# A change to a kernel

A Trainium2 kernel in Tile for eight cores. Each change is traced through the code before it is run; then its result is given, and at the end why.

## The inputs

From the reference program:

~~~python
D_MODEL = 1024
BATCH = 1
SEQ = 4096
DEPTH = 1
CHUNK = 64
N_MIXERS = 4
GROUP_WIDTH = D_MODEL // N_MIXERS
HEAD_DIM = 64
N_HEADS = GROUP_WIDTH // HEAD_DIM
RWKV_W_LORA = 64
RWKV_A_LORA = 64
RWKV_GN_EPS = 64e-5
POOL_WINDOWS = (2, 4, 8, 16)
POOL_GROUP = GROUP_WIDTH // len(POOL_WINDOWS)
MLSTM_CONV = 4
ROPE_BASE = 10000.0
D_PLE = 256
LN_EPS = 1e-5
HEAD_NORM_EPS = 1e-6
DEEPNORM_ALPHA = (2.0 * DEPTH) ** 0.25
DEEPNORM_BETA = (8.0 * DEPTH) ** -0.25
RWKV_SHIFT_COLS = 3 * GROUP_WIDTH + RWKV_W_LORA + RWKV_A_LORA
COL_SIZES = (RWKV_SHIFT_COLS, GROUP_WIDTH,
             GROUP_WIDTH, GROUP_WIDTH,
             2 * GROUP_WIDTH, GROUP_WIDTH, N_HEADS, N_HEADS,
             GROUP_WIDTH, GROUP_WIDTH,
             GROUP_WIDTH, GROUP_WIDTH, GROUP_WIDTH, GROUP_WIDTH)
N_COLS = sum(COL_SIZES)
kernel_name = "hymba_style_rwkv7_pool_mlstm_retnet_deepnorm"
_first_inputs = setup_float32
_narrow_inputs = setup_float32
~~~

The reference program's inputs, by name, type and shape, before any split over the cores:

~~~text
x: bfloat16 [1, 4096, 1024]
p: bfloat16 [1, 1, 4096, 256]
w_in: bfloat16 [1, 1024, 3976]
rw_mu: bfloat16 [1, 896]
rw_w0: bfloat16 [1, 256]
rw_w2: bfloat16 [1, 64, 256]
rw_a0: bfloat16 [1, 256]
rw_a2: bfloat16 [1, 64, 256]
rw_kk: bfloat16 [1, 256]
rw_ka: bfloat16 [1, 256]
rw_rk: bfloat16 [1, 256]
rw_ln_w: bfloat16 [1, 256]
rw_ln_b: bfloat16 [1, 256]
pl_w: bfloat16 [1, 4, 64, 64]
pl_scale: bfloat16 [1, 256]
ml_conv: bfloat16 [1, 4, 512]
ml_ib: bfloat16 [1, 4]
ml_fb: bfloat16 [1, 4]
ml_ln_w: bfloat16 [1, 256]
w_out: bfloat16 [1, 1024, 1024]
ple_w: bfloat16 [1, 256, 1024]
ple_gate: bfloat16 [1, 1024, 1024]
ln_g: bfloat16 [1, 1024]
ln_b: bfloat16 [1, 1024]
~~~

## The kernel

This version passes the check below. Parts that the changes do not touch are left out, as marked.

~~~python
import math
import ml_dtypes
import numpy as np
from concourse import bass, mybir
from concourse.libnrt import PhysicalAddress, get_dma_mask_from_physical, logical_to_physical_core_id
F32 = mybir.dt.float32
BF = mybir.dt.bfloat16
ACTF = mybir.ActivationFunctionType
ALU = mybir.AluOpType
AX = mybir.AxisListType
NPBF = ml_dtypes.bfloat16
NCORE = 8
S_LOC = 512
L = 64
NC_ = 8
ALPHA = 2.0 ** 0.25
LN32 = math.log(32.0)
C0 = 0.5 * math.exp(-0.5)
SEQAX = ("core_a", "core_b", "hbm")
O_RW, O_RWG, O_PLU, O_PLG, O_QK, O_MV, O_MO, O_MG = 0, 896, 1152, 1408, 1664, 2176, 2440, 2696
O_RQ, O_RK, O_RV, O_RG = 2952, 3208, 3464, 3720
def input_shard_spec():
    return {"p": (None, None, SEQAX, None)}
def _consts():
    P = 128
    idx = np.arange(P)
    hd = idx // 64
    same = (hd[:, None] == hd[None, :]).astype(np.float32)
    ident = np.eye(P, dtype=np.float32)
    cols = {}
    cols["ident"] = ident
    cols["jm"] = same / 64.0
    cols["jo"] = same
    cols["cm"] = ident - same / 64.0
    perm = np.zeros((P, P), np.float32)
    perm[idx ^ 1, idx] = 1.0
# ... lines 37 to 78 left out
    tri = (idx[:, None] <= idx[None, :]).astype(np.float32)
    cf = np.concatenate([ident, tri, np.ones((P, P), np.float32)], 1)
    pos = np.arange(4096, dtype=np.float64)
    inv = 10000.0 ** (-np.arange(0, 64, 2) / 64.0)
# ... lines 83 to 101 left out
    for c in range(NCORE):
        for ii in range(8):
            for p in range(2):
                if ii < c:
                    pc[c, :, ii * 2 + p] = g[2 * p + hd] ** (512.0 * (c - ii))
            pc[c, :, 16 + ii:48:8] = 0.0 if ii < c else -1e30
            pc[c, :, 48 + ii:80:8] = 1.0 if ii < c else 0.0
            pc[c, :, 80 + ii:112:8] = 0.0 if ii == 0 else 1.0
        pc[c, :, 112] = 0.0 if c == 0 else 1.0
        for p in range(2):
            w = win[2 * p + hd]
            pc[c, :, 113 + p] = 1.0 / w
            for tt in range(16):
                pc[c, :, 116 + p * 16 + tt] = w / np.minimum(tt + 1, w) if c == 0 else 1.0
    return off, cb, cf, rot.reshape(NCORE * P, 8 * 512).astype(NPBF), pc.reshape(NCORE * P, 160)
def kernel(tc, ins, outs):
    nc = tc.nc
    out = outs[0]
    off, cb_np, cf_np, rot_np, pc_np = _consts()
    cb_d = nc.inline_tensor(cb_np, name="cb")
    cf_d = nc.inline_tensor(cf_np, name="cf")
    rot_d = nc.inline_tensor(rot_np, name="rot")
    pc_d = nc.inline_tensor(pc_np, name="pcs")
    pid = nc.partition_id()
    V, A, G, T, SY = nc.vector, nc.scalar, nc.gpsimd, nc.tensor, nc.sync
    from contextlib import ExitStack
    ctx = ExitStack()
    cst = ctx.enter_context(tc.sbuf_pool(name="cst", bufs=1))
    wp = ctx.enter_context(tc.sbuf_pool(name="wp", bufs=3))
    wk = ctx.enter_context(tc.sbuf_pool(name="wk", bufs=1))
    tmp = ctx.enter_context(tc.sbuf_pool(name="tmp", bufs=2))
    ps = ctx.enter_context(tc.psum_pool(name="ps", bufs=4))
    alt = [0]
    def pst(dt=F32, tag="p"):
        if tag == "c":
            alt[0] ^= 1
            tag = "rn"[alt[0]]
        if tag == "f":
            alt[0] ^= 1
            tag = "pr"[alt[0]]
        n = 512 if dt == F32 else 1024
        return ps.tile([128, n], dt, name="ps_" + tag, tag=tag, bufs=2)
    stream = ["r"]
    FB, BB = {"r": 3, "g": 3}, {"r": 6, "g": 6, "p": 3}
    def fb(name, w=512):
        st_ = stream[0]
        return tmp.tile([128, 528], F32, name=name, tag="f" + st_, bufs=FB[st_])[:, 0:w]
    def bt_(name, w=512):
        st_ = stream[0]
        return tmp.tile([128, 516], BF, name=name, tag="b" + st_, bufs=BB[st_])[:, 0:w]
    def wkt(shape, dt, name, tag=None):
        return wk.tile(shape, dt, name=name, tag=tag or name)
    def xload(b, eng):
        t = tmp.tile([128, 1024], BF, name=f"xt{b}", tag="xt", bufs=4)
        eng.dma_start(out=t[:], in_=ins["x"][0, bass.ds(pid * 512 + b * 128, 128), :])
        return t
    cb = cst.tile([128, cb_np.shape[1]], BF, name="cbt")
    A.dma_start(out=cb[:, 0:128], in_=cb_d[:, 0:128])
    xts = [xload(b, SY) for b in range(4)]
    xh = tmp.tile([128, 1024], BF, name="xh", tag="xh", bufs=1)[0:16, :]
    SY.dma_start(out=xh[:], in_=ins["x"][0, bass.ds(((pid + 7) % 8) * 512 + 496, 16), :])
    pcs = cst.tile([128, 160], F32, name="pcst")
    A.dma_start(out=pcs[:], in_=pc_d[bass.ds(pid * 128, 128), :])
    win = ins["w_in"][0].rearrange("(k p) c -> p k c", p=128)
    def wload(src, c0, n, eng, name):
        big = n > 264
        t = wp.tile([128, 8, 512 if big else 264], BF, name="w_" + name, tag="w" if big else "ws", bufs=3 if big else 2)
        eng.dma_start(out=t[:, :, :n], in_=src[:, :, c0:c0 + n])
        return t
    wB = wload(win, 512, 384, SY, "B")
    wA = wload(win, 0, 512, SY, "A")
    SY.dma_start(out=cb[:, 128:], in_=cb_d[:, 128:])
    prow = cst.tile([48, 128], BF, name="prow")
    prows = [("rw_mu", 7), ("rw_w0", 2), ("rw_a0", 2), ("rw_kk", 2), ("rw_ka", 2), ("rw_rk", 2),
             ("rw_ln_w", 2), ("rw_ln_b", 2), ("pl_scale", 2), ("ml_ln_w", 2)]
    G.memset(prow[:], 0.0)
    po, r0 = {}, 0
    for nm, n in prows:
        G.dma_start(out=prow[r0:r0 + n, :], in_=ins[nm][0].rearrange("(r c) -> r c", c=128))
        po[nm] = r0
        r0 += n
    G.dma_start(out=prow[r0:r0 + 16, :], in_=ins["ml_conv"][0].rearrange("k (r c) -> (k r) c", c=128))
    po["conv"] = r0
    lora = cst.tile([128, 256], BF, name="lora")
    SY.dma_start(out=lora[0:64, :], in_=ins["rw_w2"][0])
    SY.dma_start(out=lora[64:128, :], in_=ins["rw_a2"][0])
    wC = wload(win, O_QK, 512, SY, "C")
    wD = wload(win, O_MV, 264, SY, "D")
    gb = cst.tile([128, 8], BF, name="gb")
    SY.dma_start(out=gb[:, 0:4], in_=ins["ml_ib"][0].partition_broadcast(128))
    SY.dma_start(out=gb[:, 4:8], in_=ins["ml_fb"][0].partition_broadcast(128))
    cf = cst.tile([128, 384], F32, name="cft")
    SY.dma_start(out=cf[:], in_=cf_d[:, :])
    wE = wload(win, O_RV, 256, SY, "E")
    rot = cst.tile([128, 8, 512], BF, name="rott")
    SY.dma_start(out=rot[:], in_=rot_d[bass.ds(pid * 128, 128), :].rearrange("p (a b) -> p a b", a=8))
    wF = wload(win, O_RQ, 512, SY, "F")
    plw = cst.tile([128, 2, 128], BF, name="plw")
    G.memset(plw[:], 0.0)
    for gi in range(4):
        o = (gi % 2) * 64
        SY.dma_start(out=plw[o:o + 64, gi // 2, o:o + 64], in_=ins["pl_w"][0, gi])
    def C(nm, a=0, b=None):
        o, n = off[nm]
        return cb[:, o + a:o + (n if b is None else b)]
    ident = C("ident")
    nf = pcs[:, 112:113]
    xT = cst.tile([128, 8, 528], BF, name="xT")
    ph = pst(BF)
    for k in range(8):
        T.transpose(ph[:, k * 16:k * 16 + 16], xh[:, k * 128:k * 128 + 128], ident[0:16, 0:16])
    V.tensor_scalar(xT[:, :, 0:16], ph[:, 0:128].rearrange("p (k c) -> p k c", k=8), nf, None, op0=ALU.mult)
    for b in range(4):
        pt = pst(BF)
        for k in range(8):
            T.transpose(pt[:, k * 128:k * 128 + 128], xts[b][:, k * 128:k * 128 + 128], ident)
        src = pt[:, :].rearrange("p (k c) -> p k c", k=8)
        dst = xT[:, :, 16 + b * 128:16 + b * 128 + 128]
        if b % 2 == 0:
            V.tensor_copy(dst, src)
        else:
            A.copy(dst, src)
    pp_ = pst(BF)
    T.transpose(pp_[:, 0:48], prow[:, :], ident[0:48, 0:48])
    pr = cst.tile([128, 48], F32, name="pr")
    V.tensor_copy(pr[:], pp_[:, 0:48])
    def PR(nm, i=0, n=1):
        return pr[:, po[nm] + i:po[nm] + i + n]
    dp = cst.tile([128, 32], F32, name="dp")
    V.tensor_scalar(dp[:, 0:7], PR("rw_mu", 0, 7), -1.0, 1.0, op0=ALU.mult, op1=ALU.add)
    V.tensor_scalar(dp[:, 7:9], PR("rw_w0", 0, 2), 0.5, None, op0=ALU.mult)
    V.tensor_scalar(dp[:, 9:11], PR("rw_a0", 0, 2), 0.5, None, op0=ALU.mult)
    V.tensor_scalar(dp[:, 11:13], PR("rw_ka", 0, 2), 0.5, None, op0=ALU.mult)
    V.tensor_scalar(dp[:, 13:15], PR("rw_ka", 0, 2), -0.5, 1.0, op0=ALU.mult, op1=ALU.add)
    V.tensor_scalar(dp[:, 15:17], PR("rw_kk", 0, 2), -1.0, None, op0=ALU.mult)
    V.memset(dp[:, 17:18], -LN32)
    for i, e in enumerate([1e-6, 4e-6, 64e-5, 4e-5]):
        V.memset(dp[:, 18 + i:19 + i], e)
    jrk = cst.tile([128, 2, 128], BF, name="jrk")
    for p in range(2):
        V.tensor_scalar(jrk[:, p, :], C("jo"), PR("rw_rk", p), None, op0=ALU.mult)
    fill = ["p"]
    def proj(w, c0, m=128):
        t = pst(tag=fill[0])
        for k in range(8):
            T.matmul(t[:m, :], lhsT=w[:, k, c0:c0 + m], rhs=xT[:, k, 16:528], start=(k == 0), stop=(k == 7))
        return t
    def halo(items):
        t = pst()
        for i, (w, c0) in enumerate(items):
            for k in range(8):
                T.matmul(t[:, i * 16:i * 16 + 16], lhsT=w[:, k, c0:c0 + 128], rhs=xT[:, k, 0:16],
                         start=(k == 0), stop=(k == 7))
        return t
    items = [(wA, 0), (wA, 128), (wA, 256), (wA, 384), (wB, 0), (wB, 128), (wB, 256)]
    hz = halo(items)
    tm0 = cst.tile([128, 7], F32, name="tm0")
    V.tensor_tensor(tm0[:].unsqueeze(2), hz[:, 0:112].rearrange("p (a b) -> p a b", a=7)[:, :, 15:16],
                    PR("rw_mu", 0, 7).unsqueeze(2), op=ALU.mult)
    zl = wk.tile([128, 8, 512], BF, name="zl")
    for j in [6, 2, 3, 0, 1, 4, 5]:
        z = proj(*items[j])
        tm = bt_("tm")
        V.tensor_copy(tm[:, 0:1], tm0[:, j:j + 1])
        A.activation(tm[:, 1:512], z[:, 0:511], ACTF.Identity, scale=PR("rw_mu", j))
        V.scalar_tensor_tensor(zl[:, j, :], z[:, :], dp[:, j:j + 1], tm, op0=ALU.mult, op1=ALU.add)
    twl = bt_("twl")[0:64, :]
    A.activation(twl[:], zl[0:64, 6, :], ACTF.Tanh)
    Ep = [wk.tile([128, 8, 65], BF, name=f"Ep{p}", tag=f"GS{p}") for p in range(2)]
    Em = [wk.tile([128, 512], BF, name=f"Em{p}", tag=f"YL{p}") for p in range(2)]
    BK = [wk.tile([128, 8, 3, 64], BF, name=f"BK{p}") for p in range(2)]
    AR = [wk.tile([128, 8, 2, 64], BF, name=f"AR{p}") for p in range(2)]
    bon = [wk.tile([128, 512], BF, name=f"bon{p}") for p in range(2)]
    Dsw = wk.tile([128, 2, 8], F32, name="Dsw")
    def c8(ap):
        return ap.rearrange("p (c t) -> p c t", c=8)
    tws = [[wk.tile([128, 512], F32, name=f"tw{p}{i}", tag=f"PB{p}{i}") for i in range(2)] for p in range(2)]
    for p in range(2):
        r_, k_, v_ = zl[:, p, :], zl[:, 2 + p, :], zl[:, 4 + p, :]
        uw = pst(tag="c")
        T.matmul(uw[:, :], lhsT=lora[0:64, p * 128:p * 128 + 128], rhs=twl[:, :], start=True, stop=True)
        ua = pst(tag="c")
        T.matmul(ua[:, :], lhsT=lora[64:128, p * 128:p * 128 + 128], rhs=zl[64:128, 6, :], start=True, stop=True)
        tw = tws[p][0]
        A.activation(tw[:], uw[:, :], ACTF.Tanh, bias=dp[:, 7 + p:8 + p], scale=0.5)
        ta = tws[p][1]
        A.activation(ta[:], ua[:, :], ACTF.Tanh, bias=dp[:, 9 + p:10 + p], scale=0.5)
    for p in range(2):
        r_, k_, v_ = zl[:, p, :], zl[:, 2 + p, :], zl[:, 4 + p, :]
        tw, ta = tws[p]
        tw1 = fb("tw1")
        V.tensor_scalar(tw1[:], tw[:], 1.0, None, op0=ALU.add)
        sc = fb("scn")
        V.tensor_tensor_scan(sc[:], C("reset"), tw1[:], 0.0, op0=ALU.mult, op1=ALU.add)
        G.memset(Ep[p][:, :, 0:1], 1.0)
        A.activation(Ep[p][:, :, 1:65], c8(sc[:]), ACTF.Exp, scale=-C0)
        A.activation(Em[p][:], sc[:], ACTF.Exp, scale=C0)
        V.tensor_copy(Dsw[0:64, p, :].unsqueeze(2), Ep[p][64:128, :, 64:65])
        V.tensor_copy(Dsw[64:128, p, :].unsqueeze(2), Ep[p][0:64, :, 64:65])
        na = bt_("na", 512)
        V.tensor_scalar(na[:], ta[:], -0.5, -0.5, op0=ALU.mult, op1=ALU.add)
        kg = bt_("kg", 512)
        V.tensor_scalar(kg[:], ta[:], dp[:, 11 + p:12 + p], dp[:, 13 + p:14 + p], op0=ALU.mult, op1=ALU.add)
        kp = bt_("kp", 512)
        V.tensor_tensor(kp[:], k_, kg[:], op=ALU.mult)
        sq = bt_("sq", 512)
        A.activation(sq[:], k_, ACTF.Square, scale=PR("rw_kk", p))
        ss = pst(tag="c")
        T.matmul(ss[:, :], lhsT=C("jo"), rhs=sq[:], start=True, stop=True)
        rn = fb("rn")
        V.tensor_scalar(rn, ss[:, :], 1e-24, None, op0=ALU.max)
# ... lines 313 to 327 left out
    SC_ = [wk.tile([128, 2080], BF, name=f"SC{p}")[:, 0:2048].rearrange("p (h c t) -> p h c t", h=2, c=8) for p in range(2)]
    SC = [[SC_[p][:, h] for h in range(2)] for p in range(2)]
    ZV = [[wk.tile([128, 8, 128], BF, name=f"ZV{p}{h}") for h in range(2)] for p in range(2)]
    BT_ = [wk.tile([128, 2, 8, 64], BF, name=f"BT{p}") for p in range(2)]
    BT = [[BT_[p][:, h] for h in range(2)] for p in range(2)]
    W_ = [wk.tile([128, 8, 128], BF, name=f"W{p}") for p in range(2)]
    PBt = [[wk.tile([128, 8, 128], BF, name=f"PB{p}{i}") for i in range(2)] for p in range(2)]
    QBt = [[wk.tile([128, 8, 128], BF, name=f"QB{p}{i}") for i in range(2)] for p in range(2)]
    RB = [[wk.tile([128, 8, 64], BF, name=f"RB{p}{i}") for i in range(2)] for p in range(2)]
    XX = [wk.tile([128, 9, 128], BF, name=f"XX{p}") for p in range(2)]
    HS = [slice(0, 64), slice(64, 128)]
    VC = [slice(0, 64), slice(64, 128)]
    KC = [slice(64, 128), slice(0, 64)]
# ... lines 341 to 348 left out
    flip = [0]
    def evac(dst, src):
        flip[0] += 1
        if flip[0] % 4:
            A.copy(dst, src)
        else:
            V.tensor_copy(dst, src)
    for p in range(2):
        for h in range(2):
# ... lines 358 to 375 left out
            for c in range(8):
                T.transpose(tv8[ks, c, :], zl[hs, 4 + p, c * 64:c * 64 + 64], ident[hs, hs])
            evac(ZV[p][h][ks, :, VC[h]], tv8[ks])
            ta_ = pst(BF, "c")
            ta8 = ta_[:, 0:512].rearrange("p (c t) -> p c t", c=8)
            for c in range(8):
                T.transpose(ta8[hs, c, :], AR[p][hs, c, 0, :], ident[hs, hs])
            evac(W_[p][hs, :, KC[h]], ta8[hs])
            tb = pst(BF, "c")
            tb8 = tb[:, 0:512].rearrange("p (c t) -> p c t", c=8)
            for c in range(8):
                T.transpose(tb8[:, c, :], BK[p][hs, c, h:h + 2, :], ident[hs, hs])
            evac(BT[p][h], tb8)
            t = pst(tag="c")
# ... lines 390 to 416 left out
    TT = [RB[p][1] for p in range(2)]
    MB = [wk.tile([128, 8, 128], BF, name=f"MB{p}", tag=f"PB{p}1") for p in range(2)]
    NN = [wk.tile([128, 8, 128], BF, name=f"NN{p}", tag=f"PB{p}0") for p in range(2)]
# ... lines 420 to 431 left out
            t = pst(tag="c")
            t8 = c8(t[:, :])
            for c in range(8):
                T.matmul(t8[ks, c, :], lhsT=ZV[p][h][hs, c, KC[h]], rhs=BT[p][h][hs, c, :], start=True, stop=True)
            V.tensor_tensor(MB[p][ks, :, ks], t8[ks], C("i64")[ks].unsqueeze(1).to_broadcast([64, 8, 64]), op=ALU.add)
        t = pst(tag="c")
        t8 = c8(t[:, :])
        for h in range(2):
            ks = HS[1 - h]
            for c in range(8):
                T.matmul(t8[ks, c, :], lhsT=BT[p][h][:, c, :], rhs=ZV[p][h][:, c, VC[h]], start=True, stop=True)
            V.tensor_tensor(NN[p][ks, :, VC[h]], t8[ks], Dsw[ks, p, :].unsqueeze(2).to_broadcast([64, 8, 64]), op=ALU.mult)
    for c in range(8):
        for p in range(2):
            t = pst(tag="c")
            T.matmul(t[:, 0:128], lhsT=MB[p][:, c, :], rhs=XX[p][:, c, :], start=True, stop=True)
            V.scalar_tensor_tensor(XX[p][:, c + 1, :], t[:, 0:128], Dsw[:, p, c:c + 1], NN[p][:, c, :], op0=ALU.mult, op1=ALU.add)
    PAY2 = wk.tile([128, 2, 192], BF, name="PAY2")
    G.memset(PAY2[:], 0.0)
    for p in range(2):
        for h in range(2):
            ks = HS[1 - h]
            t = pst(BF, "c")
            T.transpose(t[ks, 0:64], XX[p][ks, 8, KC[h]], ident[ks, ks])
            V.tensor_copy(PAY2[ks, p, ks], t[ks, 0:64])
            V.tensor_copy(PAY2[ks, p, 128:192], XX[p][ks, 8, VC[h]])
    RCV2 = cst.tile([128, 8, 384], BF, name="RCV2")
    groups = [list(range(8))]
    with tc.collective(replica_groups=groups, shared_outs=[RCV2[:]], sems=1, stream="x2") as cc:
        inc = cc.remote_dma_broadcast_einops(RCV2[:], PAY2[:].rearrange("p a b -> p (a b)"), remote_sem=cc.sems[0], repeat="R p f -> S p R f")
        cc.wait_inc(cc.sems[0], inc, acquire=[RCV2[:]])
    YR_ = [wk.tile([128, 2, 512], BF, name=f"YR{p}", tag=f"QB{p}0") for p in range(2)]
    YR = [[YR_[p][:, h] for h in range(2)] for p in range(2)]
    YL = [wk.tile([128, 512], BF, name=f"YL{p}") for p in range(2)]
    GS = [wk.tile([128, 8, 65], BF, name=f"GS{p}")[:].rearrange("p a b -> p (a b)")[:, 0:512] for p in range(2)]
    for p in range(2):
        for h in range(2):
            hs, ks = HS[h], HS[1 - h]
            t = pst(tag="c")
            t8 = c8(t[:, :])
            T.matmul(t8, lhsT=C("sha" if h == 0 else "shb"), rhs=AR[p][:, :, 1, :], start=True, stop=False, skip_group_check=True)
            for c in range(8):
                T.matmul(t8[:, c, :], lhsT=ZV[p][h][:, c, :], rhs=SC[p][h][:, c, 64:128], start=False, stop=(c == 7), skip_group_check=True)
            evac(YR[p][h], t[:, :])
            t = pst(tag="c")
            for c in range(8):
                T.matmul(t[:, c * 64:c * 64 + 64], lhsT=XX[p][ks, c, :], rhs=YR[p][h][ks, c * 64:c * 64 + 64], start=True, stop=True)
            V.tensor_tensor(YL[p][hs, :], t[hs, :], YR[p][h][hs, :], op=ALU.add)
            evac(GS[p][ks, :], t[ks, :])
    stream[0] = "g"
    hq = halo([(wC, 0), (wC, 128), (wC, 256), (wC, 384)])
    cq = wk.tile([128, 4, 512], BF, name="cq")
    for j in [2, 3, 0, 1]:
        zq = bt_("zq", 515)
        z = proj(wC, j * 128)
        V.tensor_copy(zq[:, 0:3], hq[:, j * 16 + 13:j * 16 + 16])
        A.copy(zq[:, 3:515], z[:, :])
        acc = None
        for tap in range(4):
            w_ap = pr[:, po["conv"] + tap * 4 + j:po["conv"] + tap * 4 + j + 1]
            src = zq[:, tap:tap + 512]
            nw = fb("cacc")
            if acc is None:
                A.activation(nw[:], src, ACTF.Identity, scale=w_ap)
            else:
                V.scalar_tensor_tensor(nw[:], src, w_ap, acc[:], op0=ALU.mult, op1=ALU.add)
            acc = nw
        th = bt_("th", 512)
        A.activation(th[:], acc[:], ACTF.Tanh, scale=0.5)
        V.scalar_tensor_tensor(cq[:, j, :], th[:], 1.0, acc[:], op0=ALU.add, op1=ALU.mult)
    rv = wk.tile([128, 4, 256], BF, name="rv")
    VL = wk.tile([128, 4, 4, 128], BF, name="VL")
    G.memset(VL[:], 1.0)
    gt = wk.tile([128, 4, 8], F32, name="gt")
    for b in range(4):
        t = pst()
        for k in range(8):
            T.matmul(t[:, 0:256], lhsT=xT[:, k, 16 + b * 128:144 + b * 128], rhs=wE[:, k, 0:256], start=(k == 0), stop=(k == 7))
        A.copy(rv[:, b, :], t[:, 0:256])
        t = pst()
        for k in range(8):
            T.matmul(t[:, 0:264], lhsT=xT[:, k, 16 + b * 128:144 + b * 128], rhs=wD[:, k, 0:264], start=(k == 0), stop=(k == 7))
        t2_ = t[:, 0:256].rearrange("p (a e d) -> p a e d", a=2, e=2)
        for e in range(2):
            A.copy(VL[:, b, :, :].rearrange("p (a e) d -> p a e d", e=2)[:, :, e, HS[e]], t2_[:, :, e, :])
        V.tensor_copy(gt[:, b, :], t[:, 256:264])
    gs = wk.tile([128, 16, 16], F32, name="gs")
    V.tensor_tensor(gt[:], gt[:], gb[:].unsqueeze(1).to_broadcast([128, 4, 8]), op=ALU.add)
    def g16(i, n=1):
        return gs[:, i, :].rearrange("p (b h) -> p b h", b=4)
    fr = gt[:, :, 4:8]
    V.tensor_scalar(g16(0), fr, 0.0, None, op0=ALU.min)
    V.scalar_tensor_tensor(g16(1), g16(0), 2.0, fr, op0=ALU.mult, op1=ALU.subtract)
    A.activation(g16(2), g16(1), ACTF.Exp)
    V.tensor_scalar(g16(2), g16(2), 1.0, None, op0=ALU.add)
    A.activation(g16(3), g16(2), ACTF.Ln)
    V.tensor_tensor(g16(4), g16(0), g16(3), op=ALU.subtract)
    t = pst(tag="m")
    T.matmul(t[:, 0:16], lhsT=cf[:, 128:256], rhs=gs[:, 4, :], start=True, stop=True)
    t2b = pst(tag="m")
    T.matmul(t2b[:, 0:16], lhsT=cf[:, 256:384], rhs=gs[:, 4, :], start=True, stop=True)
    V.tensor_copy(gs[:, 5, :], t2b[:, 0:16])
    V.memset(gs[:, 6, 0:4], 0.0)
    for b in range(3):
        V.tensor_tensor(gs[:, 6, 4 * b + 4:4 * b + 8], gs[:, 6, 4 * b:4 * b + 4], gs[:, 5, 4 * b:4 * b + 4], op=ALU.add)
    fseg = gs[:, 7, 0:4]
    V.tensor_tensor(fseg, gs[:, 6, 12:16], gs[:, 5, 12:16], op=ALU.add)
    V.tensor_tensor(gs[:, 8, :], t[:, 0:16], gs[:, 6, :], op=ALU.add)
    V.tensor_tensor(g16(9), gt[:, :, 0:4], g16(8), op=ALU.subtract)
    ta_ = pst(tag="m")
# ... lines 542 to 545 left out
    ar_ = wk.tile([4, 512], F32, name="ar_")
    br_ = wk.tile([4, 512], F32, name="br_")
    A.copy(ar_[:], ta_[0:4, :])
    A.copy(br_[:], tb_[0:4, :])
    Ml = wk.tile([4, 512], F32, name="Ml")
    V.tensor_tensor_scan(Ml[:], ar_[:], ar_[:], -3.0e38, op0=ALU.max, op1=ALU.max)
    dg = wk.tile([4, 8], F32, name="dg")
# ... lines 553 to 557 left out
    V.tensor_tensor(g16(11), g16(9), mend.unsqueeze(1).to_broadcast([128, 4, 4]), op=ALU.subtract)
# ... lines 559 to 561 left out
    rq = [wk.tile([128, 512], BF, name=f"rq{p}") for p in range(2)]
    rkk = [wk.tile([128, 512], BF, name=f"rk{p}") for p in range(2)]
    for i, (dst, p) in enumerate([(rkk, 0), (rkk, 1), (rq, 0), (rq, 1)]):
        isk = dst is rkk
        z = proj(wF, (256 if isk else 0) + p * 128)
        zb = bt_("zb", 512)
        A.copy(zb[:], z[:, :])
        sw = pst(tag="m")
        T.matmul(sw[:, :], lhsT=C("perm"), rhs=zb[:], start=True, stop=True)
        t1 = bt_("t1", 512)
        V.tensor_tensor(t1[:], zb[:], rot[:, (4 if isk else 0) + p, :], op=ALU.mult)
        t2 = bt_("t2", 512)
        V.tensor_tensor(t2[:], sw[:, :], rot[:, (6 if isk else 2) + p, :], op=ALU.mult)
        V.tensor_tensor(dst[p][:], t1[:], t2[:], op=ALU.add)
    KW = wk.tile([128, 6, 256], BF, name="KW", tag="BK0")[:, 0:4, :]
    KR = wk.tile([128, 6, 256], BF, name="KR", tag="BK1")[:, 0:4, :]
    t = pst(BF, "m")
    t4 = t[:, :].rearrange("p (b d) -> p b d", b=4)
    for b in range(4):
        for p in range(2):
            T.transpose(t4[:, b, p * 128:p * 128 + 128], cq[:, 2 + p, b * 128:b * 128 + 128], ident)
    V.tensor_tensor(KW.rearrange("p b (h d) -> p (b h) d", h=4), t[:, :].rearrange("p (e d) -> p e d", d=64),
                    wsg.unsqueeze(2).to_broadcast([128, 16, 64]), op=ALU.mult)
    t = pst(BF, "m")
    t4 = t[:, :].rearrange("p (b d) -> p b d", b=4)
    for b in range(4):
        for p in range(2):
            T.transpose(t4[:, b, p * 128:p * 128 + 128], rkk[p][:, b * 128:b * 128 + 128], ident)
    A.copy(KR, t4)
    PW = 276
    PAY1 = wk.tile([128, PW], BF, name="PAY1")
    for p in range(2):
        t = pst(tag="m")
        for h in range(2):
            for b in range(4):
                vsl = VL[:, b, 2 * p + h, 0:65] if h == 0 else VL[:, b, 2 * p + h, 63:128]
                T.matmul(t[HS[h], 0:65], lhsT=KW[:, b, (2 * p + h) * 64:(2 * p + h) * 64 + 64], rhs=vsl, start=(b == 0), stop=(b == 3))
        A.copy(PAY1[:, p * 65:p * 65 + 65], t[:, 0:65])
    RL = wk.tile([128, 2, 4, 64], F32, name="RL")
# ... lines 601 to 614 left out
    RCV1 = cst.tile([128, 8, PW], BF, name="RCV1")
    with tc.collective(replica_groups=groups, shared_outs=[RCV1[:]], sems=1, stream="x1") as cc:
        inc = cc.remote_dma_broadcast_einops(RCV1[:], PAY1[:], remote_sem=cc.sems[0], repeat="R p f -> S p R f")
        cc.wait_inc(cc.sems[0], inc, acquire=[RCV1[:]])
    sg = wk.tile([128, 8, 512], BF, name="sg", tag="zl")
    mxt = [wk.tile([128, 2, 512], BF, name=f"mx{i}", tag=tg) for i, tg in enumerate(["ZV11", "QB01", "ZV10", "QB11"])]
    mx = lambda k: mxt[k // 2][:, k % 2, :]
    so_ = [wk.tile([128, 512], BF, name=f"so{p}", tag=f"RB{p}0") for p in range(2)]
    def silu2(dst, z):
        th = bt_("th2", 512)
        A.activation(th[:], z[:, :], ACTF.Tanh, scale=0.5)
        V.scalar_tensor_tensor(dst, th[:], 1.0, z[:, :], op0=ALU.add, op1=ALU.mult)
    def headnorm(y_bf, eps, dst, tag="m"):
        yc = pst(tag=tag)
        T.matmul(yc[:, :], lhsT=C("cm"), rhs=y_bf, start=True, stop=True)
        sq = bt_("sqn", 512)
        A.activation(sq[:], yc[:, :], ACTF.Square)
        vr = pst(tag=tag)
        T.matmul(vr[:, :], lhsT=C("jm"), rhs=sq[:], start=True, stop=True)
        rs = fb("rs")
        A.activation(rs[:], vr[:, :], ACTF.Abs_reciprocal_sqrt, bias=dp[:, eps:eps + 1])
        V.tensor_tensor(dst, yc[:, :], rs[:], op=ALU.mult)
    SA = wk.tile([128, 8, 2, 64], BF, name="SA", tag="PB00")
# ... lines 638 to 646 left out
    SIN = wk.tile([128, 2, 128], BF, name="SIN")
    G.memset(SIN[:], 0.0)
    for h in range(2):
        ks = HS[1 - h]
        V.tensor_copy(SIN[ks, :, VC[h]], SA[ks, bass.ds(pid, 1), :, :].rearrange("p c a f -> p (c a) f"))
    for p in range(2):
        t = pst(tag="r")
# ... lines 654 to 657 left out
    m8 = wk.tile([128, 8, 32], F32, name="m8")
    def hc_(i):
        return m8[:, i, :].rearrange("p (h c) -> p h c", h=4)
    V.tensor_copy(hc_(0), sc1[:, :, 0:4].rearrange("p c h -> p h c"))
# ... lines 662 to 664 left out
    mm = wk.tile([128, 24], F32, name="mm")
# ... lines 666 to 674 left out
    wPp = wk.tile([128, 2, 8], F32, name="wPp")
# ... lines 676 to 678 left out
    cw = wk.tile([128, 8, 2, 65], F32, name="cw", tag="SC0")
    V.tensor_tensor(cw[:], RCV1[:, :, 0:130].rearrange("p c (a f) -> p c a f", a=2),
                    wPp[:].rearrange("p a c -> p c a").unsqueeze(3).to_broadcast([128, 8, 2, 65]), op=ALU.mult)
    cn = wk.tile([128, 2, 65], F32, name="cn")
    V.tensor_reduce(cn[:], cw[:].rearrange("p c a f -> p a f c"), axis=AX.X, op=ALU.add)
    CIN = wk.tile([128, 2, 128], BF, name="CIN")
# ... lines 685 to 688 left out
    rw_ = wk.tile([128, 8, 2, 64], F32, name="rw_", tag="SC1")
    V.tensor_tensor(rw_[:], RCV1[:, :, 132:260].rearrange("p c (a f) -> p c a f", a=2),
                    pcs[:, 0:16].rearrange("p (c a) -> p c a", a=2).unsqueeze(3).to_broadcast([128, 8, 2, 64]), op=ALU.mult)
    rin = wk.tile([128, 2, 64], F32, name="rin")
    V.tensor_reduce(rin[:], rw_[:].rearrange("p c a f -> p a f c"), axis=AX.X, op=ALU.add)
    RP = wk.tile([128, 2, 4, 128], BF, name="RP", tag="BT0")
# ... lines 695 to 697 left out
    dnp = wk.tile([128, 1040], F32, name="dnp", tag="SC0")[:, 0:1024].rearrange("p (a t) -> p a t", a=2)
    hbs = [wk.tile([128, 512], BF, name=f"hb{p}", tag=f"AR{p}") for p in range(2)]
    MR = bt_("MR", 512)
# ... lines 701 to 704 left out
    for i in range(2):
# ... lines 706 to 708 left out
        V.tensor_tensor(MR[64 * i + 32:64 * i + 36, :], nM[i][:], hi[:], op=ALU.subtract)
    def SEL(i):
        return C("sel", i * 128, i * 128 + 128)
    for p in range(2):
# ... lines 713 to 723 left out
        for h in range(2):
# ... lines 725 to 729 left out
            T.matmul(nbm[:, :], lhsT=SEL(hd), rhs=MR[:], start=True, stop=False)
            T.matmul(nbm[:, :], lhsT=ident, rhs=C("negm").unsqueeze(1).to_broadcast([128, 4, 128]), start=False, stop=True)
            num = pst(tag="m")
            T.matmul(num[:, :], lhsT=CIN[hs, p, :], rhs=qh[hs, :], start=True, stop=False, skip_group_check=True)
            for b in range(4):
                n = 512 - 128 * b
                D = bt_("D", 512)
# ... lines 737 to 743 left out
                V.tensor_tensor(Pb[:, 0:n], st[:, 0:n], D[:, 0:n], op=ALU.mult)
                T.matmul(num[:, b * 128:512], lhsT=VL[:, b, hd, :], rhs=Pb[:, 0:n], start=False, stop=(b == 3), skip_group_check=True)
            A.activation(dnp[hs, p, :], num[ks, :], ACTF.Abs)
            A.copy(hb[hs, :], num[hs, :])
        V.tensor_tensor(dnp[:, p, :], dnp[:, p, :], fl[:], op=ALU.max)
    yrs = [wk.tile([128, 512], BF, name=f"yr{p}", tag=f"RB{p}1") for p in range(2)]
    for p in range(2):
# ... lines 751 to 761 left out
        for b in range(4):
            T.matmul(y[:, b * 128:b * 128 + 128], lhsT=RP[:, p, b, :], rhs=rq[p][:, b * 128:b * 128 + 128], start=(b == 0), stop=False, skip_group_check=True)
        for h in range(2):
            hc = (2 * p + h) * 64
            for b in range(4):
                T.matmul(y[HS[h], b * 128:b * 128 + 128], lhsT=rv[:, b, hc:hc + 64], rhs=Pms[h][:, b, :], start=False, stop=(b == 3), skip_group_check=True)
        A.copy(yrs[p][:], y[:, :])
    fill[0] = "f"
    stream[0] = "p"
    wG = wload(win, O_MO, 512, SY, "G")
    wK = wload(win, O_RG, 256, SY, "K")
    wJ = wload(win, O_RWG, 256, SY, "J")
    wH = wload(win, O_PLU, 512, SY, "H")
    for p in range(2):
        z = proj(wG, p * 128)
# ... lines 777 to 787 left out
    for p in range(2):
# ... lines 789 to 793 left out
        s2 = fb("s2", 527)
        s4 = fb("s4", 527)
        G.tensor_tensor(s2[:, 1:527], u[:, 1:527], u[:, 0:526], op=ALU.add)
        if p == 0:
            G.tensor_tensor(s4[64:128, 3:527], s2[64:128, 3:527], s2[64:128, 1:525], op=ALU.add)
            G.tensor_copy(s4[0:64, 15:527], s2[0:64, 15:527])
            res = s4
        else:
            G.tensor_tensor(s4[:, 3:527], s2[:, 3:527], s2[:, 1:525], op=ALU.add)
            G.tensor_tensor(s2[:, 7:527], s4[:, 7:527], s4[:, 3:523], op=ALU.add)
            G.tensor_tensor(s4[64:128, 15:527], s2[64:128, 15:527], s2[64:128, 7:519], op=ALU.add)
            G.tensor_copy(s4[0:64, 15:527], s2[0:64, 15:527])
            res = s4
        G.tensor_tensor(res[:, 15:31], res[:, 15:31], pcs[:, 116 + p * 16:132 + p * 16], op=ALU.mult)
        stream[0] = "p"
        dd = bt_("dd", 512)
        V.scalar_tensor_tensor(dd[:], res[:, 15:527], pcs[:, 113 + p:114 + p], u[:, 15:527], op0=ALU.mult, op1=ALU.subtract)
        t = pst(tag="f")
        T.matmul(t[:, :], lhsT=plw[:, p, :], rhs=dd[:], start=True, stop=True)
        V.scalar_tensor_tensor(mx(2 + p), t[:, :], PR("pl_scale", p), sg[:, 2 + p, :], op0=ALU.mult, op1=ALU.mult)
    stream[0] = "p"
    ptk = tmp.tile([128, 1024], BF, name="ptk", tag="xh", bufs=1)[:].rearrange("p (b d) -> p b d", b=4)
    SY.dma_start(out=ptk, in_=ins["p"][0, 0].rearrange("(b p) d -> p b d", p=128))
    plew = [wk.tile([128, 1024], BF, name=f"plew{k}", tag=["W1", "BT1"][k]) for k in range(2)]
    for k in range(2):
        SY.dma_start(out=plew[k][:], in_=ins["ple_w"][0, k * 128:k * 128 + 128, :])
    pT = wk.tile([128, 2, 512], BF, name="pT", tag="W0")
    t = pst(BF, "f")
    for b in range(4):
        for k in range(2):
            T.transpose(t[:, k * 512 + b * 128:k * 512 + b * 128 + 128], ptk[:, b, k * 128:k * 128 + 128], ident)
    A.copy(pT[:], t[:, :].rearrange("p (k c) -> p k c", k=2))
    gview = ins["ple_gate"][0].rearrange("(k p) c -> p k c", p=128)
    wPG = [wload(gview, 512 * n, 512, SY, f"PG{n}") for n in range(2)]
    pre = cst.tile([128, 4, 1024], BF, name="pre", tag="rott")
    def ple_block(b):
        xb = xload(b, SY)
        G.tensor_scalar(xb[:], xb[:], 2.0 * ALPHA, None, op0=ALU.mult)
        for n in range(2):
            tg = pst(tag="f")
            for k in range(8):
                T.matmul(tg[:, :], lhsT=xT[:, k, 16 + b * 128:144 + b * 128], rhs=wPG[n][:, k, :], start=(k == 0), stop=(k == 7))
            tp = pst(tag="f")
            for k in range(2):
                T.matmul(tp[:, :], lhsT=pT[:, k, b * 128:b * 128 + 128], rhs=plew[k][:, n * 512:n * 512 + 512], start=(k == 0), stop=(k == 1))
            th = bt_("thp", 512)
            A.activation(th[:], tg[:, :], ACTF.Tanh, scale=0.5)
            pl = bt_("pl")
            V.scalar_tensor_tensor(pl[:], th[:], 1.0, tp[:, :], op0=ALU.add, op1=ALU.mult)
            G.tensor_tensor(pre[:, b, n * 512:n * 512 + 512], xb[:, n * 512:n * 512 + 512], pl[:], op=ALU.add)
    for b in range(2):
        ple_block(b)
    stream[0] = "g"
    for p in range(2):
        yn = bt_("yn")
        headnorm(YL[p][:], 20, yn[:])
        t2 = bt_("yt2")
        V.tensor_scalar(t2[:], yn[:], PR("rw_ln_w", p), PR("rw_ln_b", p), op0=ALU.mult, op1=ALU.add)
        V.tensor_tensor(t2[:], t2[:], bon[p][:], op=ALU.add)
        V.tensor_tensor(mx(p), t2[:], sg[:, p, :], op=ALU.mult)
    for p in range(2):
        yn = bt_("yn")
        headnorm(yrs[p][:], 18, yn[:])
        V.tensor_tensor(mx(6 + p), yn[:], sg[:, 6 + p, :], op=ALU.mult)
    for p in range(2):
        A.activation(dnp[:, p, :], dnp[:, p, :], ACTF.Abs_reciprocal_sqrt)
        A.activation(dnp[:, p, :], dnp[:, p, :], ACTF.Square)
        hn_ = bt_("hn")
        V.tensor_tensor(hn_[:], hbs[p][:], dnp[:, p, :], op=ALU.mult)
        ho = bt_("ho", 512)
        V.scalar_tensor_tensor(ho[:], so_[p][:], 1.0, hn_[:], op0=ALU.add, op1=ALU.mult)
        yn = bt_("yn")
        headnorm(ho[:], 19, yn[:])
        V.scalar_tensor_tensor(mx(4 + p), yn[:], PR("ml_ln_w", p), sg[:, 4 + p, :], op0=ALU.mult, op1=ALU.mult)
    stream[0] = "p"
    for b in range(2, 4):
        ple_block(b)
    oview = ins["w_out"][0].rearrange("(k p) c -> p k c", p=128)
    wO = [wload(oview, 512 * n, 512, SY, f"O{n}") for n in range(2)]
    lng = [wk.tile([128, 1024], BF, name=f"lng{i}", tag=f"ZV0{i}") for i in range(2)]
    SY.dma_start(out=lng[0][:], in_=ins["ln_g"][0].partition_broadcast(128))
    SY.dma_start(out=lng[1][:], in_=ins["ln_b"][0].partition_broadcast(128))
    gat = [nc.dram_tensor(f"gat{b}", [8, 128, 1024], BF) for b in range(4)]
    NE = 8
    with tc.collective(replica_groups=groups, shared_outs=[g[:, :, :] for g in gat], sems=4, stream="out") as cc:
        for b in range(4):
            vv = wk.tile([128, 1024], F32, name="vv", tag=f"SC{b % 2}")
            for n in range(2):
                t = pst(tag="prnm"[b])
                for i, k in enumerate([2, 3, 6, 7, 4, 5, 0, 1]):
                    T.matmul(t[:, :], lhsT=mx(k)[:, b * 128:b * 128 + 128], rhs=wO[n][:, k, :], start=(i == 0), stop=(i == 7))
                V.tensor_tensor(vv[:, n * 512:n * 512 + 512], t[:, :], pre[:, b, n * 512:n * 512 + 512], op=ALU.add)
            st = tmp.tile([128, 2, 6], F32, name="bst", tag="bst")
            for n in range(2):
                V.bn_stats(st[:, n, :], vv[:, n * 512:n * 512 + 512])
            mv = tmp.tile([128, 4], F32, name="mv", tag="mv")
            V.bn_aggr(mv[:, 0:2], st[:])
            A.activation(mv[:, 2:3], mv[:, 1:2], ACTF.Abs_reciprocal_sqrt, bias=dp[:, 21:22])
            V.scalar_tensor_tensor(mv[:, 3:4], mv[:, 0:1], -1.0, mv[:, 2:3], op0=ALU.mult, op1=ALU.mult)
            ost = tmp.tile([128, 1024], BF, name="ost", tag="xt", bufs=4)
            A.activation(ost[:], vv[:], ACTF.Identity, bias=mv[:, 3:4], scale=mv[:, 2:3])
            V.tensor_tensor(ost[:], ost[:], lng[0][:], op=ALU.mult)
            V.tensor_tensor(ost[:], ost[:], lng[1][:], op=ALU.add)
            for arm in tc.SwitchCoreId([mybir.EngineType.Pool], n=128):
                rank = arm.logical % 8
                src = int(arm) % 128
                dst = logical_to_physical_core_id(arm.logical - rank, arm.node_id_4, trn_type="TRN2")
                ok = get_dma_mask_from_physical(src, dst)
                eng = [e for e in range(16) if ok >> e & 1][:NE]
                assert len(eng) == NE, (src, dst, hex(ok))
                pa = PhysicalAddress.from_phys(dst)
                cc.remote_dma(gat[b][rank], ost[:], remote_sem=cc.sems[b], pid=pa.pnc, routing_id=pa.rid,
                              dma_engine_mask=sum(1 << e for e in eng))
                if rank == 0:
                    cc.wait_inc(cc.sems[b], 8 * NE, acquire=[gat[b][:, :, :]])
    ov = out[0].rearrange("(r b p) d -> b r p d", r=8, b=4)
    with tc.If(pid == 0):
        for b in range(4):
            (SY if b % 2 else A).dma_start(out=ov[b], in_=gat[b][:, :, :])
    ctx.close()
~~~

## The check

Each version is built for the chip and then run in the instruction-level simulator with its race detector on. The run must end, and the outputs must be finite and agree with the reference within bounds. A version can fail by a data race, a semaphore race, a deadlock, NaN or inf, wrong values, a read of memory that it has not written, or a refusal by the build. The simulator fills memory that was never written with NaN and refuses most reads of bytes that still belong to an earlier tile. Tile gives a tile its slot at its first write; tiles of one tag take their slots in the order in which the code first writes them, while other ready work may be reordered; a deadlock over slots is found when the kernel is built.

## Change 1, to the kernel above

~~~diff
--- before.py
+++ after.py
@@ -841,8 +841,6 @@
             pl = bt_("pl")
             V.scalar_tensor_tensor(pl[:], th[:], 1.0, tp[:, :], op0=ALU.add, op1=ALU.mult)
             G.tensor_tensor(pre[:, b, n * 512:n * 512 + 512], xb[:, n * 512:n * 512 + 512], pl[:], op=ALU.add)
-    for b in range(2):
-        ple_block(b)
     stream[0] = "g"
     for p in range(2):
         yn = bt_("yn")
@@ -866,8 +864,6 @@
         headnorm(ho[:], 19, yn[:])
         V.scalar_tensor_tensor(mx(4 + p), yn[:], PR("ml_ln_w", p), sg[:, 4 + p, :], op0=ALU.mult, op1=ALU.mult)
     stream[0] = "p"
-    for b in range(2, 4):
-        ple_block(b)
     oview = ins["w_out"][0].rearrange("(k p) c -> p k c", p=128)
     wO = [wload(oview, 512 * n, 512, SY, f"O{n}") for n in range(2)]
     lng = [wk.tile([128, 1024], BF, name=f"lng{i}", tag=f"ZV0{i}") for i in range(2)]
@@ -875,8 +871,10 @@
     SY.dma_start(out=lng[1][:], in_=ins["ln_b"][0].partition_broadcast(128))
     gat = [nc.dram_tensor(f"gat{b}", [8, 128, 1024], BF) for b in range(4)]
     NE = 8
+    ov = out[0].rearrange("(r b p) d -> b r p d", r=8, b=4)
     with tc.collective(replica_groups=groups, shared_outs=[g[:, :, :] for g in gat], sems=4, stream="out") as cc:
         for b in range(4):
+            ple_block(b)
             vv = wk.tile([128, 1024], F32, name="vv", tag=f"SC{b % 2}")
             for n in range(2):
                 t = pst(tag="prnm"[b])
@@ -906,8 +904,6 @@
                               dma_engine_mask=sum(1 << e for e in eng))
                 if rank == 0:
                     cc.wait_inc(cc.sems[b], 8 * NE, acquire=[gat[b][:, :, :]])
-    ov = out[0].rearrange("(r b p) d -> b r p d", r=8, b=4)
-    with tc.If(pid == 0):
-        for b in range(4):
-            (SY if b % 2 else A).dma_start(out=ov[b], in_=gat[b][:, :, :])
+            with tc.If(pid == 0):
+                SY.dma_start(out=ov[b], in_=gat[b][:, :, :])
     ctx.close()
~~~

### Trace

1. Hunks in order.
 - Hunk 1 removes `ple_block(0)` and `ple_block(1)` from before the head norms. They touch PSUM tags `p`/`r` through `pst(tag="f")`, the `bp` and `xt` slots, `pre`, and the weights `wPG`.
 - Hunk 2 removes `ple_block(2)` and `ple_block(3)` from before the `wO` loads (pool tag `w`).
 - Hunk 3 moves `ov` up and calls `ple_block(b)` at the head of each output trip, inside the collective.
 - Hunk 4 moves the output DMA into each trip, under its own `tc.If(pid == 0)`, all on SY.

2. Names and moved reads. `ov` needs only `out`, so its new place is harmless. `pre[:, b, ...]` is written by `ple_block(b)` and read by the `vv` add later in the same trip, so every byte has a writer before its reader. `stream[0]` is `"p"` at the loop and nothing in the loop changes it; `ple_block` uses `bt_` only, and `BB["p"]` exists. No missing name.

3. Weight slots. `wload` gives widths above 264 the tag `w` with `bufs=3`. In code order the `w` tiles are B, A, C, F, G, H, PG0, PG1, O0, O1 (D, E, K and J have widths of at most 264 and take `ws`). Once PG0 and PG1 are written, the third slot is H's and then goes to O0, after H's projections. O1 therefore needs a slot from PG0, PG1 or O0.
 - PG0's last reader is the n=0 matmul of `ple_block(3)`, and PG1's is the n=1 matmul there.
 - O0's last reader is the n=0 matmul group of trip b=3.
 Before the change all four `ple_block` calls stood ahead of the `wO` line, so PG0 could finish first. Now all four stand after it.

4. Question: can `ple_block(3)` be scheduled ahead of the first use of O1, since other ready work may be reordered? Its matmul operands `xT`, `pT`, `wPG` and `plew` do not depend on `wO`. A constraint to test is the PSUM tags. `t = pst(tag="prnm"[b])` gives trip 0 two tiles of tag `p`, trip 1 two of `r`, trip 2 two of `n`, trip 3 two of `m`. In each trip the second tile is first written by a matmul with `rhs=wO[1][:, k, :]`.

5. The `f` tiles of `ple_block`: `alt[0] ^= 1` alternates `"pr"`, so each call takes four tiles, two of `p` and two of `r`. Both `tg` tiles share one tag and both `tp` tiles the other, and four flips leave the parity unchanged between trips. The `prnm` calls do not flip it.
 - If `tg` is on `p`: tag `p` order is tg(0,0), tg(0,1), out(0,0), out(0,1), tg(1,0), and so on. tg(1,0) cannot be first written before out(0,1), which needs O1.
 - If `tg` is on `r`: tag `r` order is tg(0,0), tg(0,1), tg(1,0), tg(1,1), out(1,0), out(1,1), tg(2,0), and so on. tg(2,0) cannot come before out(1,1), which also needs O1.
 Either way tg(3,0) and tg(3,1), the last readers of PG0 and PG1, come after a tile whose first write needs O1.

6. The cycle: the O1 load waits for a `w` slot; PG0 and PG1 free theirs only after `ple_block(3)`; its `tg` tiles wait in their tag behind out(0,1) or out(1,1); that tile waits for the O1 load. The O0 route is no better: O0 is released after trip 3's n=0 group, which reads `mx` and `wO[0]` only, but its tile is of tag `m`.

7. Correction to the last point: the tag `m` tiles of trip 3 are out(3,0) then out(3,1), and trip 2's are on `n`, so tag order alone does not hold out(3,0) behind `p` or `r`. O0's release, however, also needs trip 0's and trip 1's n=0 groups, plus out(2,0) and out(3,0). If those all ran early, O0 could be freed for O1. Can they? On tag `r`, out(1,0) comes after the two `r` tiles of `ple_block(1)`. With `tg` on `p` those are `tp` tiles, and `tp` on `r` need not wait for `tg` to be written. But both must be released within two `r` slots before out(1,0) gets one. Their only reader is the `pl` op, which needs `th`, which needs tg(1,0), blocked on `p` behind out(0,1). With `tg` on `r`, tp(1,0) on `p` is blocked likewise; its `pl` precedes th(1,1) in tag `bp`, so th(1,1) stalls and tg(1,1) keeps one `r` slot. tg(1,0) is released, so out(1,0) can take the other.

8. That leaves the `tg`-on-`r` parity with a possible early O0 release through out(2,0) and out(3,0). Each trip's `tc.If(pid == 0)` is a discrete unit reading `gat[b]`, after that trip's `wait_inc`. Trip 0's output needs out(0,1), hence O1, so code past trip 0's If being scheduled before it would be needed. Trips 1 to 3 stand after the If in program order, and an early schedule across it is not something the printed code arranges.

9. Remaining place: four Ifs on SY after `wait_inc(..., acquire=[gat[b]])`; each read follows its own acquire. No race shows there.

10. Weighing: the slot cycle on tag `w` is met at build, ahead of any run. The forecast is a deadlock: O1 has no slot while PG0 and PG1 still serve `ple_block` calls behind O1's own consumers.

Verdict before the run: it deadlocks (chance of passing: 4 in 100).

### Result

The version deadlocked.

~~~text
concourse.bass_interp.DeadlockException: Deadlock detected!
Tile w_O1_2455 (needed by I-2456, InstDMACopy from kernel.py::169) is waiting for a slot of tag 'w' of pool 'wp' (bufs=3); all of that tag's slots are held by w_O0_2453, w_PG0_2364, w_PG1_2366.
Tile ps_r_2718 (needed by I-2719, InstMatmult from kernel.py::882) is waiting for a slot of tag 'r' of pool 'ps' (bufs=2); all of that tag's slots are held by ps_r_2692, ps_r_2709.
If the tiles on a line above must be live at the same time, raise bufs= for their tag or give some of them another tag.
Core 0, ins I-2513, InstMatmult from kernel.py::882 deadlocked waiting for instruction I-2456, InstDMACopy from kernel.py::169 to complete in instruction I-2513
Core 0, ins I-2514, InstMatmult from kernel.py::882 deadlocked waiting for instruction I-2456, InstDMACopy from kernel.py::169 to complete in instruction I-2514
Core 0, ins I-2514, InstMatmult from kernel.py::882 deadlocked waiting for instruction I-2513, InstMatmult from kernel.py::882 to start in instruction I-2514
Core 0, ins I-2515, InstMatmult from kernel.py::882 deadlocked waiting for instruction I-2514, InstMatmult from kernel.py::882 to start in instruction I-2515
Core 0, ins I-2518, InstMatmult from kernel.py::882 deadlocked waiting for instruction I-2456, InstDMACopy from /
~~~

## Trying a fix

Steps 3 to 6 found it: w_O1_2455 lacks a slot while w_O0_2453, w_PG0_2364 and w_PG1_2366 hold all three. The r tiles fit step 7's case of `tg` on `p`. O1 can leave tag `w`; the two `ws` slots hold 264 columns each, enough for its halves.

~~~diff
--- before.py
+++ after.py
@@ -866,5 +866,5 @@
     stream[0] = "p"
     oview = ins["w_out"][0].rearrange("(k p) c -> p k c", p=128)
-    wO = [wload(oview, 512 * n, 512, SY, f"O{n}") for n in range(2)]
+    wO = [wload(oview, 0, 512, SY, "O0")] + [wload(oview, 512 + 256 * n, 256, SY, f"O{n + 1}") for n in range(2)]
     lng = [wk.tile([128, 1024], BF, name=f"lng{i}", tag=f"ZV0{i}") for i in range(2)]
     SY.dma_start(out=lng[0][:], in_=ins["ln_g"][0].partition_broadcast(128))
@@ -879,6 +879,7 @@
             for n in range(2):
                 t = pst(tag="prnm"[b])
-                for i, k in enumerate([2, 3, 6, 7, 4, 5, 0, 1]):
-                    T.matmul(t[:, :], lhsT=mx(k)[:, b * 128:b * 128 + 128], rhs=wO[n][:, k, :], start=(i == 0), stop=(i == 7))
+                for wt, o, m in ([(wO[0], 0, 512)] if n == 0 else [(wO[1], 0, 256), (wO[2], 256, 256)]):
+                    for i, k in enumerate([2, 3, 6, 7, 4, 5, 0, 1]):
+                        T.matmul(t[:, o:o + m], lhsT=mx(k)[:, b * 128:b * 128 + 128], rhs=wt[:, k, 0:m], start=(i == 0), stop=(i == 7))
                 V.tensor_tensor(vv[:, n * 512:n * 512 + 512], t[:, :], pre[:, b, n * 512:n * 512 + 512], op=ALU.add)
             st = tmp.tile([128, 2, 6], F32, name="bst", tag="bst")
~~~

The two halves follow K and J in `ws`, whose readers are likely all gate projections ahead of the loop, so neither waits for `ple_block`. SBUF does not grow. The two PSUM groups of 256 columns run one after the other, as in `halo`, so the second start keeps the first half's data. The main risk left is the unproven `tc.If` inside the open collective, which the deadlock could have hidden. Chance of passing: 82 in 100.

The patched version passed the check.

The pass confirms that O1 fits outside tag `w` and that the `tc.If` inside the open collective is accepted; it was not run on a chip. The patch cures the fault and keeps the whole change. It gives up one 512-column matmul group per trip for two of 256 columns, and uses the `ws` slots. Where K and J are last read was a guess at left-out lines. Raising `bufs` of tag `w` to 4 is another place, if SBUF has 8 KiB per partition left.

## Why change 1 failed

When all slots of its tag are taken, a tile gets one only after all readers of an earlier holder, and tiles of one tag are first written in code order; the stated check gives the order, and the message shows slots held by tiles with readers to come. Before the change all four `ple_block` calls stood ahead of the `wO` loads, so PG0 and PG1 could be released without any tile that needs O1.

On a chip. The build stops while the instructions are being ordered, so no program exists and nothing reaches a chip.

The trace in hindsight. The forecast was right, and steps 3 to 6 decided it, apart from the last reason of step 6: that O0's last tile is of tag `m` does not hold O0, as step 7 says. O0 stays held because out(1,0), which also reads it, has no `r` slot. The ids on the `r` line settle the parity that step 7 left open: ps_r_2692 and ps_r_2709 are 17 apart, one n trip of `ple_block`, and the second stands 9 before ps_r_2718, as tp(1,1) does before out(1,0), while a `tg` tile would stand 18 before. So `tg` is on `p`. That branch of step 7 overstates one thing: with two `r` slots, the release of one `tp` tile, not of both, would have given out(1,0) a slot; neither could be released.

Step 8 misleads where it says early scheduling across the If "is not something the printed code arranges": the two `r` holders belong to `ple_block(1)`, after trip 0's If, so work past it did take slots. Step 8 served only the parity that did not occur. Step 9 found no race in the four Ifs; the failing version never got far enough to test that, and the patched version, which keeps those Ifs, passed.

To carry over. When the readers of a rotating tag's tiles move behind the first write of a later tile of that tag, list the slot holders at that write and check that all readers of at least one of them can run without the new tile, following the order in every other tag that they depend on as well.
